# A change to a kernel

A Trainium2 kernel in raw Bass. Each change is traced through the code before it is run; then its result is given, and at the end why.

## The inputs

From the reference program:

~~~python
D_MODEL = 2048
BATCH = 1
SEQ = 256
DEPTH = 1
N_MIXERS = 3
EPS = 1e-6
PLE_DIM = 256
D_FF = -(-8 * D_MODEL // (3 * 256)) * 256
SB_HEAD_DIM = 128
SB_HEADS = D_MODEL // SB_HEAD_DIM
Q_BLOCK = 128
S5_GROUP = 16
S5_GROUPS = D_MODEL // S5_GROUP
S5_STATE = 64
S5_CHUNK = 128
ML_HEADS = 8
ML_QK_DIM = D_MODEL // ML_HEADS // 2
ML_V_DIM = D_MODEL // ML_HEADS
ML_NQK = ML_HEADS * ML_QK_DIM
ML_IN = 2 * ML_NQK + 2 * D_MODEL + 2 * ML_HEADS
ML_CHUNK = 128
N_SB = (DEPTH + 2) // N_MIXERS
N_S5 = (DEPTH + 1) // N_MIXERS
N_ML = DEPTH // N_MIXERS
kernel_name = "hybrid_sb_s5_mlstm_trunk"
_drawn_inputs = setup_inputs
def setup_inputs(seed: int = 0) -> dict:
    key = jax.random.key(seed)
    ks = iter(jax.random.split(key, 40))
    def nrm(shape, scale):
        return jax.random.normal(next(ks), shape, jnp.float32) * scale
    D = D_MODEL
    G, P, GS = S5_GROUPS, S5_STATE, S5_GROUP
    n_idx = jnp.arange(P, dtype=jnp.float32)
    f_bias = jnp.linspace(3.0, 6.0, ML_HEADS, dtype=jnp.float32)
    return {
        "x": nrm((BATCH, SEQ, D), 1.0),
        "p": nrm((DEPTH, BATCH, SEQ, PLE_DIM), 1.0),
        "norm_mix": 1.0 + nrm((DEPTH, D), 0.02),
        "norm_ffn": 1.0 + nrm((DEPTH, D), 0.02),
        "sb_w_in": nrm((N_SB, D, 3 * D), D ** -0.5),
        "sb_q_gain": 1.0 + nrm((N_SB, SB_HEAD_DIM), 0.02),
        "sb_k_gain": 1.0 + nrm((N_SB, SB_HEAD_DIM), 0.02),
        "sb_w_out": nrm((N_SB, D, D), D ** -0.5),
        "s5_w_in": nrm((N_S5, D, D), D ** -0.5),
        "s5_lam_re": -0.5 * jnp.exp(nrm((N_S5, G, P), 0.05)),
        "s5_lam_im": math.pi * n_idx + nrm((N_S5, G, P), 0.05),
        "s5_log_dt": jax.random.uniform(next(ks), (N_S5, G), jnp.float32, math.log(1e-3), math.log(1e-1)),
        "s5_b_re": nrm((N_S5, G, P, GS), (2 * GS) ** -0.5),
        "s5_b_im": nrm((N_S5, G, P, GS), (2 * GS) ** -0.5),
        "s5_c_re": nrm((N_S5, G, GS, P), (2 * P) ** -0.5),
        "s5_c_im": nrm((N_S5, G, GS, P), (2 * P) ** -0.5),
        "s5_d": nrm((N_S5, G, GS), 1.0),
        "s5_w_glu": nrm((N_S5, D, D), D ** -0.5),
        "s5_w_out": nrm((N_S5, D, D), D ** -0.5),
        "ml_w_in": nrm((N_ML, D, ML_IN), D ** -0.5),
        "ml_gate_bias": jnp.concatenate([jnp.zeros((ML_HEADS,), jnp.float32), f_bias])[None, :] + nrm((N_ML, 2 * ML_HEADS), 0.1),
        "ml_head_gain": 1.0 + nrm((N_ML, ML_HEADS, ML_V_DIM), 0.02),
        "ml_w_out": nrm((N_ML, D, D), D ** -0.5),
        "ffn_w_gate": nrm((DEPTH, D, D_FF), D ** -0.5),
        "ffn_w_up": nrm((DEPTH, D, D_FF), D ** -0.5),
        "ffn_w_down": nrm((DEPTH, D_FF, D), D_FF ** -0.5),
        "ple_norm": 1.0 + nrm((DEPTH, D), 0.02),
        "ple_w_gate": nrm((DEPTH, D, D), D ** -0.5),
        "ple_w_proj": nrm((DEPTH, PLE_DIM, D), PLE_DIM ** -0.5),
    }
def setup_inputs(seed=0):
    import zlib
    import numpy as np
    out = dict(_drawn_inputs(seed))
    spreads = {}
    factors = {'norm_mix': 4.145, 'norm_ffn': 4.869, 'sb_q_gain': 8.0, 'sb_k_gain': 8.0, 'ple_norm': 8.0}
    for name, (base, spread) in spreads.items():
        noise = np.random.default_rng([zlib.crc32(name.encode()), seed]).standard_normal(out[name].shape)
        drawn = base * np.exp(spread * noise) if base else spread * noise
        out[name] = __import__('jax').numpy.asarray(drawn.astype(out[name].dtype))
    for name, factor in factors.items():
        out[name] = (out[name] * factor).astype(out[name].dtype)
    return out
~~~

## The kernel

This version passes the check below. Parts that the changes do not touch are left out, as marked.

~~~python
import itertools
from contextlib import ExitStack
import numpy as np
import concourse.bass as bass
from concourse import mybir
F32 = mybir.dt.float32
F32R = mybir.dt.float32r
ACT = mybir.ActivationFunctionType
ALU = mybir.AluOpType
AX_X = mybir.AxisListType.X
P = 128
NT = 512
# ... lines 13 to 17 left out
def trunk(nc, x_in, p_in, g_mix, g_ffn, w_in, g_q, g_k, w_o, w_gate, w_up, w_down, g_ple, w_pg, w_pp, out):
    _, SEQ, D = x_in.shape
    TB = SEQ // P
    KD = D // P
    FF = w_gate.shape[1]
# ... lines 23 to 25 left out
    HEADS = D // HD
    HG = NT // HD
    GROUPS = HEADS // HG
    XN = D // NT
    FN = FF // NT
    CB = NT // P
    assert TB == 2 and HD == P and D % NT == 0 and FF % NT == 0 and KP == 2 and KD == 16 and HG == 4
    D_UNITS = [[2 * i, 2 * i + 1] for i in range(KD // 2)]
    F_UNITS = ([[2 * i, 2 * i + 1] for i in range(6)] + [[c] for c in range(12, 16)]
               + [[2 * i, 2 * i + 1] for i in range(8, KF // 2)])
    G_UNITS = [[2 * i, 2 * i + 1] for i in range(5)] + [[c] for c in range(10, KD)]
    DU, FU, EU = len(D_UNITS), len(F_UNITS), len(G_UNITS) + 1
    AU = 3 * DU
    CU = 2 * DU
    B_HEAD = [(t, D_UNITS[u]) for t in range(2) for u in range(6)] + [(t, D_UNITS[u]) for t in range(2) for u in (6, 7)]
    BH = len(B_HEAD)
    B_END = [B_HEAD.index((t, D_UNITS[7])) for t in range(2)]
    assert all(n % RING == 0 for n in (AU, CU, FU, EU, BH, DU))
    A0 = 0
    B0 = A0 + GROUPS * AU
    B2 = B0 + BH
    C0 = B2 + (XN - 2) * DU
    D0 = C0 + FN * CU
    E0 = D0 + XN * FU
    TA, TBO = 0, 3 * GROUPS
    TC = TBO + XN
    TD = TC + 2 * FN
# ... lines 53 to 73 stand in the diff
        def row(name, shape, dt=F32, where=ctx):
            return where.enter_context(nc.sbuf_tensor(name, shape, dt, align_bytes=ROW))
        def sem(name):
            return ctx.enter_context(nc.semaphore(name))
        x = row("x", [P, TB, D])
        xT = [row("xT_hi", [P, KD, SEQ], F32R), row("xT_lo", [P, KD, SEQ], F32R)]
        pT = [row("pT_hi", [P, KP, SEQ], F32R), row("pT_lo", [P, KP, SEQ], F32R)]
        raw = row("raw", [P, RING, 2, NT])
        w_parts = [row("w_hi", [P, RING, 2, NT], F32R), row("w_lo", [P, RING, 2, NT], F32R)]
        stage = row("stage", [P, TB, NT])
        ident = row("ident", [P, P])
        junk = sb("junk", [P, NT])
        early = sb("early", [P, 1])
        gains = sb("gains", [P, 3 * KD + 2])
        MIX, FFN, PLE, QG, KG = 0, KD, 2 * KD, 3 * KD, 3 * KD + 1
# ... lines 89 to 99 left out
        with ExitStack() as attention:
            def at(name, shape, dt=F32):
                return sb(name, shape, dt, attention)
            def at_row(name, shape, dt=F32):
                return row(name, shape, dt, attention)
            oT = [at_row("oT_hi", [P, HEADS, SEQ], F32R), at_row("oT_lo", [P, HEADS, SEQ], F32R)]
            normed = at_row("normed", [P, TB, NT])
            qT = [at_row("qT_hi", [P, HG, SEQ], F32R), at_row("qT_lo", [P, HG, SEQ], F32R)]
            kT = [at_row("kT_hi", [P, HG, SEQ], F32R), at_row("kT_lo", [P, HG, SEQ], F32R)]
# ... lines 109 to 116 left out
            mix_rows = at_row("mix_rows", [KD, P])
            gain_rows = at_row("gain_rows", [2 * KD + 2, P])
            squares = at("squares", [P, TB, NT])
            softplus = at("softplus", [P, 3 * P])
            neg_log_1m = at("neg_log_1m", [P, 3 * P])
# ... lines 122 to 128 stand in the diff
        T = [ctx.enter_context(nc.psum_tensor(f"T{i}", [P, 2, SEQ], F32)) for i in range(2)]
        O = T[1]
        landed = [sem(f"landed{s}") for s in range(RING)]
        hi_ready = sem("hi_ready")
        lo_ready = sem("lo_ready")
        unit_used = sem("unit_used")
        half_done = sem("half_done")
        acc_free = [[sem(f"acc_free{i}{tb}") for tb in range(TB)] for i in range(2)]
# ... lines 137 to 140 left out
        zeroed = sem("zeroed")
        consts_ready = sem("consts_ready")
        parts_ready = sem("parts_ready")
        gains_turned = sem("gains_turned")
        gains_ready = sem("gains_ready")
# ... lines 146 to 154 stand in the diff
        squares_ready = sem("squares_ready")
        head_ssq_ready = sem("head_ssq_ready")
        head_scale_ready = sem("head_scale_ready")
        z_ready = sem("z_ready")
        act_step = sem("act_step")
# ... lines 160 to 177 left out
        def left(eng, pair, tiles):
            for tb in range(TB):
                eng.wait_ge(acc_free[pair][tb], tiles)
        def rounds_of_set(k):
            return SETS0_T0 + k + 1, SETS0_T1 + k + 1
# ... lines 183 to 186 left out
        def _(sp):
            def load(U, u, blocks, columns):
                n = len(blocks)
                if not isinstance(U, int) or U >= RING:
                    sp.wait_ge(lo_ready, U - RING + 1)
                src = columns[blocks[0] * P:(blocks[0] + n) * P, :].rearrange("(k p) n -> p k n", p=P)
                sp.dma_start(raw[:, slot(u), 0:n, :], src).then_inc(landed[slot(u)], 16)
            def group(g, skip=0):
                for part in range(skip, 3):
                    columns = w_in[:, part * D:(part + 1) * D][:, bass.ts(g, NT)]
                    for u in range(DU):
                        load(A0 + g * AU + part * DU + u, part * DU + u, D_UNITS[u], columns)
# ... lines 199 to 234 left out
        def _(pool):
# ... lines 236 to 248 left out
            def inverse_root(r, ms, n, step):
                t = newton[:, 0:n]
                pool.wait_ge(pool_step, step)
                pool.tensor_tensor(r, ms, minus_half[:, 0:n], ALU.pow).then_inc(pool_step, 1)
                pool.wait_ge(pool_step, step + 1)
                pool.tensor_tensor(t, r, r, ALU.mult).then_inc(pool_step, 1)
                pool.wait_ge(pool_step, step + 2)
                pool.tensor_tensor(t, t, ms, ALU.mult).then_inc(pool_step, 1)
                pool.wait_ge(pool_step, step + 3)
                pool.tensor_scalar(t, t, -0.5, 1.5, ALU.mult, ALU.add).then_inc(pool_step, 1)
                pool.wait_ge(pool_step, step + 4)
                pool.tensor_tensor(r, r, t, ALU.mult).then_inc(pool_step, 1)
            NORM_STEPS = 8
            HEAD_STEPS = 9
            def norm(which, step):
                pool.wait_ge(x_ssq_ready, XN * TB * (which + 1))
                pool.tensor_tensor(pair_sum[:, :, :], x_ssq[:, 0:2, :], x_ssq[:, 2:4, :], ALU.add).then_inc(pool_step, 1)
                pool.wait_ge(pool_step, step + 1)
                pool.tensor_tensor(mean_sq[:, :], pair_sum[:, 0, :], pair_sum[:, 1, :], ALU.add).then_inc(pool_step, 1)
                pool.wait_ge(pool_step, step + 2)
                pool.tensor_scalar(mean_sq[:, :], mean_sq[:, :], 1.0 / D, EPS, ALU.mult, ALU.add).then_inc(pool_step, 1)
                inverse_root(rstd[:, :], mean_sq[:, :], TB, step + 3)
                pool.wait_ge(pool_step, step + 8)
                pool.tensor_tensor(rstd2[:, :], rstd[:, :], rstd[:, :], ALU.mult).then_inc(rstd_ready, 1)
            def head_norm(n, scale, step, pair_before, tiles_before):
                pool.wait_ge(head_ssq_ready, n + 1)
                pool.wait_ge(rstd_ready, 1)
                for tb in range(TB):
                    part = slice(tb * HG, (tb + 1) * HG)
                    pool.tensor_scalar(head_ms[:, part], head_ssq[:, part], rstd2[:, tb:tb + 1], 1.0 / HD,
                                       ALU.mult, ALU.mult).then_inc(pool_step, 1)
                pool.wait_ge(pool_step, step + 2)
                pool.tensor_scalar(head_ms[:, :], head_ms[:, :], EPS, 1.0, ALU.add, ALU.mult).then_inc(pool_step, 1)
                inverse_root(head_r[:, :], head_ms[:, :], HALF_MS, step + 3)
                pool.wait_ge(pool_step, step + 8)
                left(pool, pair_before, tiles_before)
                for tb in range(TB):
                    part = slice(tb * HG, (tb + 1) * HG)
                    last = pool.tensor_scalar(head_scale[:, part], head_r[:, part], rstd[:, tb:tb + 1], scale,
                                              ALU.mult, ALU.mult)
                    last.then_inc(pool_step if tb == 0 else head_scale_ready, 1)
            def store_x(t, pair, tiles):
                left(pool, pair, tiles)
                pool.tensor_copy(x[:, :, bass.ts(t, NT)], stage[:, :, :]).then_inc(x_stored, 1)
# ... lines 293 to 299 left out
            for t in range(XN):
                store_x(t, *B_LEFT[t])
            norm(1, heads_end)
            with nc.Fori(0, XN, engines=[mybir.EngineType.Pool], hint_back_edge=True) as t:
                store_x(t, 0, D_P0 + t + 1)
            norm(2, heads_end + NORM_STEPS)
        @block.scalar
        def _(act):
# ... lines 308 to 310 left out
            def hi(U, u, n):
                act.wait_ge(landed[slot(u)], 16 * (U // RING + 1) if isinstance(U, int) else U * (16 // RING) + 16 - slot(u) * (16 // RING))
                if not isinstance(U, int) or U >= RING:
                    act.wait_ge(unit_used, U - RING + 1)
                act.activation(w_parts[0][:, slot(u), 0:n, :], raw[:, slot(u), 0:n, :], ACT.Copy).then_inc(hi_ready, 1)
            def turn_x(r):
                act.wait_ge(T_ready, r + 1)
                for k in range(2):
                    c = 2 * r + k
                    last = act.activation(xT[0][:, c, :], T[r % 2][:, k, :], ACT.Copy, scale=gains[:, MIX + c:MIX + c + 1])
                last.then_inc(turned_hi, 1)
            def turn_tile(t, gain, k):
                for b in range(2):
                    act.wait_ge(T_ready, SETS0 + 2 * k + b + 1)
                    for i in range(2):
                        c = t * CB + 2 * b + i
# ... lines 327 to 332 stand in the diff
                    act.wait_ge(x_ssq_ready, done * TB + tb)
                    act.activation(junk[:, :], stage[:, tb, :], ACT.Square,
                                   accum_out=x_ssq[:, bass.ds(t, 1), tb:tb + 1].rearrange("p a b -> p (a b)")).then_inc(x_ssq_ready, 1)
            def square_heads(U, tile, n, pair):
                act.wait_ge(head_ssq_ready, n)
                act.wait_ge(half_done, tile + 1)
                act.activation(squares[:, 0, :], acc[pair][0][:, :], ACT.Square)
                act.wait_ge(unit_used, U + 1)
                act.activation(squares[:, 1, :], acc[pair][1][:, :], ACT.Square).then_inc(squares_ready, 1)
            def turn_heads(to, gain, r, pair_of_heads):
                act.wait_ge(T_ready, X_ROUNDS + r + 1)
                act.activation(to[0][:, 2 * pair_of_heads:2 * pair_of_heads + 2, :], T[0][:, :, :], ACT.Copy,
                               scale=gains[:, gain:gain + 1]).then_inc(turned_hi, 1)
            def keep_v(g, U):
                for tb in range(TB):
                    if tb == 0:
                        act.wait_ge(half_done, 3 * g + 3)
                    else:
                        act.wait_ge(unit_used, U + 1)
                    act.activation(v[0][:, tb, :], acc[0][tb][:, :], ACT.Copy, scale=rstd[:, tb:tb + 1]).then_inc(v_hi_ready, 1)
            def softplus_of(h):
# ... lines 354 to 357 left out
                act.activation(softplus[:, :], softplus[:, :], ACT.Exp, scale=-1.0).then_inc(act_step, 1)
                act.wait_ge(act_step, 2 * h + 2)
                act.activation(softplus[:, :], softplus[:, :], ACT.Ln, bias=1.0).then_inc(softplus_ready, 1)
            def weights_of(h, i):
# ... lines 362 to 364 left out
                act.activation(weight_parts[i % 2][0][:, :], weight[i][:, :], ACT.Copy).then_inc(weight_hi_ready, 1)
            def keep_o(h):
                act.wait_ge(o_ready, h + 1)
                act.activation(oT[0][:, bass.ds(h, 1), :].rearrange("p a s -> p (a s)"), O[:, 0, :], ACT.Copy).then_inc(oT_hi_ready, 1)
# ... lines 369 to 376 left out
            def group(g, first=False):
                U0 = A0 + g * AU
                for u in range(AU):
# ... lines 380 to 382 left out
                    hi(U0 + u, u, 2)
                    if first and u == DU:
                        act.wait_ge(T_ready, X_ROUNDS)
                        act.activation(pT[0][:, :, :], T[0][:, :, :], ACT.Copy).then_inc(turned_hi, 1)
# ... lines 387 to 392 left out
                    for part, (to, gain) in enumerate(((qT, QG), (kT, KG))):
                        end = (part + 1) * DU - 1
                        if u == end + 3:
                            square_heads(U0 + end, 3 * g + part, 2 * g + part, part)
                        if u == end + 8:
                            turn_heads(to, gain, 4 * g + 2 * part, 0)
                        if u == min(end + 10, AU - 1):
                            turn_heads(to, gain, 4 * g + 2 * part + 1, 1)
            group(0, first=True)
            with nc.Fori(1, GROUPS, engines=[mybir.EngineType.Activation], hint_back_edge=True) as g:
                group(g)
            for u, (t, blocks) in enumerate(B_HEAD):
                hi(B0 + u, u, len(blocks))
# ... lines 406 to 437 stand in the diff
                        if first:
# ... lines 439 to 445 stand in the diff
                            else:
                                act.wait_ge(unit_used, U0 + DU)
                            act.activation(stage[:, tb, :], acc[0][tb][:, :], ACT.Sigmoid,
                                           scale=rstd[:, tb:tb + 1]).then_inc(sig_ready, 1)
            gate_up(0, first=True)
            with nc.Fori(1, FN, engines=[mybir.EngineType.Activation], hint_back_edge=True) as j:
                gate_up(j)
            def down(n, first=False):
                for u in range(FU):
# ... lines 455 to 464 stand in the diff
            def gate_out(n, U):
                act.wait_ge(rstd_ready, 3)
                act.wait_ge(x_stored, 2 * XN)
                act.wait_ge(T_ready, SETS0 + 2 * E_SET + 2)
                act.wait_ge(x_final, n * TB)
                for tb in range(TB):
                    if tb == 0:
                        act.wait_ge(half_done, TE + 2 * n + 1)
                    else:
                        act.wait_ge(unit_used, U + 1)
                    act.activation(stage[:, tb, :], acc[0][tb][:, :], ACT.Sigmoid,
                                   scale=rstd[:, tb:tb + 1]).then_inc(acc_free[0][tb], 1)
            def store_out(n):
                for tb in range(TB):
                    act.wait_ge(x_final, n * TB + tb + 1)
                    act.dma_start(out[0, tb * P:(tb + 1) * P, :][:, bass.ts(n, NT)],
                                  x[:, tb, bass.ts(n, NT)]).then_inc(out_done, 16)
            def embed(n, first=False):
                U0 = E0 + n * EU
                for u in range(EU):
                    hi(U0 + u, u, len(G_UNITS[u]) if u < EU - 1 else KP)
                    if first and u == 3:
                        square_tile(XN - 1, 0, E_P0, 3 * XN - 1)
                    if first and u == 5:
                        turn_tile(XN - 1, PLE, E_SET)
# ... lines 490 to 496 left out
            gate_out(XN - 1, E0 + XN * EU - 2)
# ... lines 498 to 500 left out
        def _(dve):
            def lo(U, u, n):
                dve.wait_ge(hi_ready, U + 1)
                dve.tensor_tensor(w_parts[1][:, slot(u), 0:n, :], raw[:, slot(u), 0:n, :],
                                  w_parts[0][:, slot(u), 0:n, :].bitcast(F32), ALU.subtract).then_inc(lo_ready, 1)
            def turn_block(c, gain, b, k):
# ... lines 507 to 511 left out
            def turn_tile(t, gain, k):
                for b in range(2):
                    dve.wait_ge(turned_hi, SETS0 + 2 * k + b + 1)
                    turn_block(t * CB + 2 * b, gain, b, 0)
                    turn_block(t * CB + 2 * b + 1, gain, b, 1).then_inc(T_free[b], 1)
# ... lines 517 to 521 left out
            def norm_heads(n, pair, rounds):
                dve.wait_ge(head_scale_ready, n + 1)
                dve.wait_ge(T_ready, X_ROUNDS + rounds)
                for tb in range(TB):
                    factor = head_scale[:, tb * HG:(tb + 1) * HG].unsqueeze(2).broadcast_to([P, HG, HD])
                    dve.tensor_tensor(normed[:, tb, :].rearrange("p (h d) -> p h d", d=HD),
                                      acc[pair][tb][:, :].rearrange("p (h d) -> p h d", d=HD),
                                      factor, ALU.mult).then_inc(acc_free[pair][tb], 1)
            def turn_heads(to, gain, r, pair_of_heads):
                part = slice(2 * pair_of_heads, 2 * pair_of_heads + 2)
                dve.wait_ge(turned_hi, X_ROUNDS + r + 1)
                dve.scalar_tensor_tensor(out=to[1][:, part, :], in0=T[0][:, :, :], scalar=gains[:, gain:gain + 1],
                                         in1=to[0][:, part, :].bitcast(F32), op0=ALU.mult,
                                         op1=ALU.subtract).then_inc(T_free[0], 1)
            def keep_v(g):
                for tb in range(TB):
                    dve.wait_ge(v_hi_ready, TB * g + tb + 1)
                    dve.scalar_tensor_tensor(out=v[1][:, tb, :], in0=acc[0][tb][:, :], scalar=rstd[:, tb:tb + 1],
                                             in1=v[0][:, tb, :].bitcast(F32), op0=ALU.mult,
                                             op1=ALU.subtract).then_inc(acc_free[0][tb], 1)
            def log_terms(h, i):
# ... lines 543 to 547 left out
                dve.scalar_tensor_tensor(out=weight[i][:, :], in0=Z[:, 0:3 * P], scalar=0.0, in1=softplus[:, :],
                                         op0=ALU.min, op1=ALU.subtract).then_inc(z_free, 1)
# ... lines 550 to 552 left out
                dve.tensor_tensor(neg[1][:, :], neg_log_1m[:, :], neg[0][:, :].bitcast(F32),
                                  ALU.subtract).then_inc(neg_lo_ready, 1)
            def exponent(h, i):
                dve.wait_ge(rest_ready, h + 1)
                dve.wait_ge(z_free, h + 1)
                dve.tensor_tensor(weight[i][:, :], weight[i][:, :], R[:, 0:3 * P], ALU.subtract).then_inc(exponent_ready, 1)
            def weights_lo(h, i):
                dve.wait_ge(weight_hi_ready, h + 1)
                parts = weight_parts[i % 2]
                dve.tensor_tensor(parts[1][:, :], weight[i][:, :], parts[0][:, :].bitcast(F32),
                                  ALU.subtract).then_inc(weight_lo_ready, 1)
            def keep_o(h):
                dve.wait_ge(oT_hi_ready, h + 1)
                dve.tensor_tensor(oT[1][:, bass.ds(h, 1), :].rearrange("p a s -> p (a s)"), O[:, 0, :],
                                  oT[0][:, bass.ds(h, 1), :].rearrange("p a s -> p (a s)").bitcast(F32),
                                  ALU.subtract).then_inc(oT_ready, 1)
# ... lines 569 to 578 left out
            def group(g, first=False):
                U0 = A0 + g * AU
                for u in range(AU):
                    if first and u < DU:
                        dve.wait_ge(turned_hi, u + 1)
                        turn_block(2 * u, MIX, u % 2, 0)
                        turn_block(2 * u + 1, MIX, u % 2, 1).then_inc(T_free[u % 2], 1)
                    lo(U0 + u, u, 2)
                    if first and u == DU + 1:
                        dve.wait_ge(gains_turned, 2)
                        dve.tensor_copy(gains[:, KD:], Z[:, KD:3 * KD + 2]).then_inc(gains_ready, 1)
                        dve.wait_ge(gains_ready, 2)
                    if first and u == DU:
                        dve.wait_ge(turned_hi, X_ROUNDS)
                        dve.tensor_tensor(pT[1][:, :, :], T[0][:, :, :], pT[0][:, :, :].bitcast(F32),
                                          ALU.subtract).then_inc(T_free[0], 1)
# ... lines 595 to 600 left out
                    if first and 1 <= u <= DU:
# ... lines 602 to 606 left out
                        dve.tensor_tensor_reduce(junk[:, :], part, part, 1.0, 0.0, ALU.mult, ALU.add,
# ... lines 608 to 612 left out
                    for part, (to, gain) in enumerate(((qT, QG), (kT, KG))):
                        end = (part + 1) * DU - 1
                        if u == end + 3:
                            sum_heads(2 * g + part)
                        if u == end + 6:
                            norm_heads(2 * g + part, part, 4 * g + 2 * part)
                        if u == end + 8:
                            turn_heads(to, gain, 4 * g + 2 * part, 0)
                        if u == min(end + 10, AU - 1):
                            turn_heads(to, gain, 4 * g + 2 * part + 1, 1)
            dve.wait_ge(gains_turned, 1)
            dve.tensor_copy(gains[:, 0:KD], Z[:, 0:KD]).then_inc(gains_ready, 1)
            dve.wait_ge(gains_ready, 1)
# ... lines 626 to 633 stand in the diff
                    if tb == 0:
                        dve.wait_ge(half_done, tile + 1)
                    else:
                        dve.wait_ge(unit_used, U + 1)
                    dve.tensor_tensor(stage[:, tb, :], acc[pair][tb][:, :], x[:, tb, bass.ts(t, NT)],
                                      ALU.add).then_inc(acc_free[pair][tb], 1)
            for u, (t, blocks) in enumerate(B_HEAD):
                lo(B0 + u, u, len(blocks))
# ... lines 642 to 679 stand in the diff
                    dve.wait_ge(acc_free[0][tb], C_P0 + j + 1)
                    if tb == 0:
                        dve.wait_ge(half_done, TC + 2 * j + 2)
                    else:
                        dve.wait_ge(unit_used, U + 1)
                    dve.tensor_tensor(stage[:, tb, :], stage[:, tb, :], acc[1][tb][:, :], ALU.mult).then_inc(acc_free[1][tb], 1)
            def gate_up(j, first=False):
                U0 = C0 + j * CU
                for u in range(CU):
# ... lines 689 to 699 stand in the diff
                        for tb in range(TB):
                            dve.wait_ge(sig_ready, TB * j + tb + 1)
                            dve.scalar_tensor_tensor(out=stage[:, tb, :], in0=acc[0][tb][:, :], scalar=rstd2[:, tb:tb + 1],
                                                     in1=stage[:, tb, :], op0=ALU.mult, op1=ALU.mult).then_inc(acc_free[0][tb], 1)
            gate_up(0, first=True)
            with nc.Fori(1, FN, engines=[mybir.EngineType.DVE], hint_back_edge=True) as j:
                gate_up(j)
            def down(n, first=False):
                for u in range(FU):
                    lo(D0 + n * FU + u, u, len(F_UNITS[u]))
                    if u == 1:
# ... lines 711 to 721 stand in the diff
            def add_embedding(n, U):
                for tb in range(TB):
                    dve.wait_ge(acc_free[0][tb], E_P0 + n + 1)
                    if tb == 0:
                        dve.wait_ge(half_done, TE + 2 * n + 2)
                    else:
                        dve.wait_ge(unit_used, U + 1)
                    dve.tensor_tensor(stage[:, tb, :], stage[:, tb, :], acc[1][tb][:, :], ALU.mult).then_inc(acc_free[1][tb], 1)
                    dve.wait_ge(acc_free[1][tb], E_P1 + n + 1)
                    part = x[:, tb, bass.ts(n, NT)]
                    dve.tensor_tensor(part, part, stage[:, tb, :], ALU.add).then_inc(x_final, 1)
            def embed(n, first=False):
                U0 = E0 + n * EU
                for u in range(EU):
# ... lines 736 to 742 stand in the diff
                        turn_tile(XN - 1, PLE, E_SET)
            embed(0, first=True)
            with nc.Fori(1, XN, engines=[mybir.EngineType.DVE], hint_back_edge=True) as n:
                embed(n)
            add_embedding(XN - 1, E0 + XN * EU - 1)
        @block.tensor
        def _(pe):
            TERMS = ((0, 0), (0, 1), (1, 0))
            def products(U, u, parts, blocks, pair, start, stop, before):
                pe.wait_ge(lo_ready, U + 1)
                for tb in range(TB):
                    if start:
                        pe.wait_ge(acc_free[pair][tb], before)
                    for i, c in enumerate(blocks):
                        for n, (a, w) in enumerate(TERMS):
                            last = pe.matmul(acc[pair][tb][:, :], parts[a][:, c, tb * P:(tb + 1) * P],
                                             w_parts[w][:, slot(u), i, :],
                                             start=(start and i == 0 and n == 0),
                                             stop=(stop and i == len(blocks) - 1 and n == 2))
                    if tb == TB - 1:
                        last.then_inc(unit_used, 1)
                    elif stop:
                        last.then_inc(half_done, 1)
            def turn(b, source, pairs, before):
                pe.wait_ge(T_free[b], before)
                for k in range(2):
                    for tb in range(TB):
                        last = pe.transpose(T[b][:, k, tb * P:(tb + 1) * P],
                                            source[:, tb, (pairs + k) * P:(pairs + k + 1) * P], ident[:, :])
                last.then_inc(T_ready, 1)
            def turn_stage(k, *stages):
                for pair, tiles in stages:
                    left(pe, pair, tiles)
                turn(0, stage, 0, SETS0_T0 + k)
                turn(1, stage, 2, SETS0_T1 + k)
            def three(out_ap, stationary, moving, start, stop):
                for n, (a, b) in enumerate(TERMS):
                    last = pe.matmul(out_ap, stationary[a], moving[b], start=(start and n == 0),
                                     stop=(stop and n == 2), skip_group_check=True)
                return last
            def scores(h, i, g):
                left_T0 = (X_ROUNDS + 1) // 2 + 4 * (g + 1)
                pe.wait_ge(T_free[0], left_T0)
# ... lines 786 to 793 left out
            def rest(h, i):
                pe.wait_ge(neg_lo_ready, h + 1)
                pe.wait_ge(exponent_ready, h)
                for n, part in enumerate(neg_parts[i % 2]):
                    pe.matmul(R[:, 0:3 * P], later[:, :], part[:, :], start=(n == 0), stop=False)
                    last = pe.matmul(R[:, P:2 * P], ones[:, :], part[:, 2 * P:3 * P], start=False, stop=(n == 1))
                last.then_inc(rest_ready, 1)
# ... lines 801 to 824 left out
            def group(g, first=False):
                U0 = A0 + g * AU
                for u in range(AU):
                    part, k = divmod(u, DU)
                    if first and u < DU:
# ... lines 830 to 834 left out
                        pe.wait_ge(T_free[u % 2], u // 2 + 1)
# ... lines 836 to 839 left out
                    for i in range(2):
                        for m in range(2):
                            if u == (i + 1) * DU + 4 + 2 * m:
                                left(pe, i, (A_P0 + 2 * g, A_P1 + g)[i] + 1)
                                turn(0, normed, 2 * m, (X_ROUNDS + 1) // 2 + 4 * g + 2 * i + m)
                    before = A_P1 + g if part == 1 else A_P0 + 2 * g + part // 2
                    products(U0 + u, u, xT, D_UNITS[k], part % 2, k == 0, k == DU - 1, before)
# ... lines 847 to 858 left out
            with nc.Fori(1, GROUPS, engines=[mybir.EngineType.PE], hint_back_edge=True) as g:
                group(g)
            for u, (t, blocks) in enumerate(B_HEAD):
                attend(u, GROUPS - 1, B_EVERY)
                if blocks[-1] >= HEADS - HG:
# ... lines 864 to 882 stand in the diff
                gate_up(j)
# ... lines 884 to 894 stand in the diff
                down(n)
            def embed(n, first=False):
                for u in range(EU):
                    U = E0 + n * EU + u
                    if first and u == 2:
                        turn_stage(E_SET, (0, E_P0))
# ... lines 901 to 907 stand in the diff
            embed(0, first=True)
            with nc.Fori(1, XN, engines=[mybir.EngineType.PE], hint_back_edge=True) as n:
                embed(n)
_INS = ["x", "p", "norm_mix", "norm_ffn", "sb_w_in", "sb_q_gain", "sb_k_gain", "sb_w_out",
# ... lines 912 to 928 left out
~~~

## The check

Each version is built for the chip and then run in the instruction-level simulator with its race detector on. The run must end, and the outputs must be finite and agree with the reference within bounds. A version can fail by a data race, a semaphore race, a deadlock, NaN or inf, wrong values, a read of memory that it has not written, or a refusal by the build. The simulator fills memory that was never written with NaN and refuses most reads of bytes that still belong to an earlier tile.

## Change 1, to the kernel above

~~~diff
--- before.py
+++ after.py
@@ -53,21 +53,24 @@
     TE = TD + XN
     A_P0, A_P1 = 0, 0
     B_P0, B_P1 = 2 * GROUPS, GROUPS
-    C_P0, C_P1 = B_P0 + XN - 1, B_P1 + 1
+    C_P0, C_P1 = B_P0 + 2, B_P1 + 2
     D_P0 = C_P0 + FN
     E_P0, E_P1 = D_P0 + XN, C_P1 + FN
     X_ROUNDS = KD // 2 + 1
-    B_LEFT = [(0, B_P0 + 1), (1, B_P1 + 1), (0, B_P0 + 2), (0, B_P0 + 3)]
+    B_LEFT = [(0, B_P0 + 1), (1, B_P1 + 1), (0, B_P0 + 2), (1, B_P1 + 2)]
     SETS0 = X_ROUNDS + 4 * GROUPS
     SETS0_T0, SETS0_T1 = (X_ROUNDS + 1) // 2 + 4 * GROUPS, X_ROUNDS // 2
-    C_SET, D_SET, E_SET = XN - 1, XN, 2 * XN - 1
+    C_SET, E_SET = 0, 1
+    LAST = XN - 1
+    F_TURN, H_TURN, P_TURN = 0, LAST, LAST + FN
     A_EVERY, B_EVERY = 3, 2
     R_AT, W_AT = 3, 6
     Q = 32
     QN = P // Q
-    HID_AT, HID_UNITS = 2, 5
-    quadrants = list(itertools.product(range(QN), range(QN)))
-    HID_TURNS = [quadrants[i * QN * QN // HID_UNITS:(i + 1) * QN * QN // HID_UNITS] for i in range(HID_UNITS)]
+    QUADRANTS = list(itertools.product(range(QN), range(QN)))
+    TURN_AT, TURN_UNITS = 2, 5
+    TURN_HI, TURN_LO = TURN_AT + TURN_UNITS + 1, TURN_AT + TURN_UNITS + 2
+    B_ADD, B_TURN, B_UNITS, B_HI, B_LO = (0, 5, 11), (1, 7, 13), 4, (5, 11, 17), (6, 12, 18)
     with ExitStack() as ctx:
         def sb(name, shape, dt=F32, where=ctx):
             return where.enter_context(nc.sbuf_tensor(name, shape, dt, align_bytes=32))
@@ -122,7 +125,7 @@
             weight = [at(f"weight{i}", [P, 3 * P]) for i in range(HG)]
             masks = at("masks", [P, 3, P])
         hT = [row("hT_hi", [P, KF, SEQ], F32R), row("hT_lo", [P, KF, SEQ], F32R)]
-        hid = row("hid", [P, CB, SEQ])
+        side = row("side", [P, CB, SEQ])
         acc = [[ctx.enter_context(nc.psum_tensor(f"acc{i}{tb}", [P, NT], F32)) for tb in range(TB)] for i in range(2)]
         Z = ctx.enter_context(nc.psum_tensor("Z", [P, NT], F32))
         R = ctx.enter_context(nc.psum_tensor("R", [P, NT], F32))
@@ -146,9 +149,9 @@
         T_ready = sem("T_ready")
         T_free = [sem("T_free0"), sem("T_free1")]
         turned_hi = sem("turned_hi")
-        hid_ready = sem("hid_ready")
-        hid_hi_ready = sem("hid_hi_ready")
-        hT_ready = sem("hT_ready")
+        side_ready = sem("side_ready")
+        side_hi_ready = sem("side_hi_ready")
+        side_lo_ready = sem("side_lo_ready")
         x_ssq_ready = sem("x_ssq_ready")
         rstd_ready = sem("rstd_ready")
         pool_step = sem("pool_step")
@@ -327,6 +330,13 @@
                         last = act.activation(xT[0][:, bass.ds(c, 1), :].rearrange("p a s -> p (a s)"), T[b][:, i, :], ACT.Copy,
                                               scale=gains[:, bass.ds(gain + c, 1)])
                     last.then_inc(turned_hi, 1)
+            def side_hi(k, t, gain):
+                act.wait_ge(side_ready, k + 1)
+                for i in range(CB):
+                    c = t * CB + i
+                    last = act.activation(xT[0][:, bass.ds(c, 1), :].rearrange("p a s -> p (a s)"), side[:, i, :], ACT.Copy,
+                                          scale=gains[:, bass.ds(gain + c, 1)])
+                last.then_inc(side_hi_ready, 1)
             def square_tile(t, pair, tiles, done):
                 left(act, pair, tiles)
                 for tb in range(TB):
@@ -406,32 +416,28 @@
                 if u == 1:
                     keep_v(GROUPS - 1, B0 - 1)
                 attend(u, GROUPS - 1, B_EVERY)
-            for u in range(DU):
+            for u in range(2 * DU):
                 hi(B2 + u, u, 2)
-                for t in range(2):
-                    end = B_END[t] - BH
-                    if u == end + 4:
+                for t in range(LAST):
+                    if u == B_ADD[t] + 1:
                         square_tile(t, *B_LEFT[t], XN + t)
-                    if u == end + 6:
-                        turn_tile(t, FFN, t)
-            for u in range(DU):
-                hi(B2 + DU + u, u, 2)
-                if u == 3:
-                    square_tile(2, *B_LEFT[2], XN + 2)
-                if u == 5:
-                    turn_tile(2, FFN, 2)
+                    if u == B_HI[t]:
+                        side_hi(F_TURN + t, t, FFN)
             def hidden_hi(j):
-                act.wait_ge(hid_ready, j + 1)
-                act.activation(hT[0][:, bass.ds(j * CB, CB), :], hid[:, :, :], ACT.Copy).then_inc(hid_hi_ready, 1)
+                act.wait_ge(side_ready, H_TURN + j + 1)
+                act.activation(hT[0][:, bass.ds(j * CB, CB), :], side[:, :, :], ACT.Copy).then_inc(side_hi_ready, 1)
             def gate_up(j, first=False):
                 U0 = C0 + j * CU
                 for u in range(CU):
                     hi(U0 + u, u, 2)
+                    for t in range(LAST):
+                        if first and u == B_HI[t] - 2 * DU:
+                            side_hi(F_TURN + t, t, FFN)
                     if first and u == 3:
-                        square_tile(XN - 1, *B_LEFT[XN - 1], 2 * XN - 1)
+                        square_tile(LAST, *B_LEFT[LAST], 2 * XN - 1)
                     if first and u == 5:
-                        turn_tile(XN - 1, FFN, XN - 1)
-                    if not first and u == HID_AT + HID_UNITS:
+                        turn_tile(LAST, FFN, C_SET)
+                    if not first and u == TURN_HI:
                         hidden_hi(j - 1)
                     if u == DU + 2:
                         act.wait_ge(rstd_ready, 2)
@@ -439,7 +445,7 @@
                             act.wait_ge(T_ready, SETS0 + 2 * C_SET + 2)
                             act.wait_ge(x_stored, XN)
                         else:
-                            act.wait_ge(hid_ready, j)
+                            act.wait_ge(side_ready, H_TURN + j)
                         for tb in range(TB):
                             if tb == 0:
                                 act.wait_ge(half_done, TC + 2 * j + 1)
@@ -455,10 +461,11 @@
                     hi(D0 + n * FU + u, u, len(F_UNITS[u]))
                     if u == 3 and not first:
                         square_tile(n - 1, 0, D_P0 + n, 2 * XN + n - 1)
-                    if first and u == HID_AT + HID_UNITS:
-                        hidden_hi(FN - 1)
-                    if not first and u == 5:
-                        turn_tile(n - 1, PLE, D_SET + n - 1)
+                    if u == TURN_HI:
+                        if first:
+                            hidden_hi(FN - 1)
+                        else:
+                            side_hi(P_TURN + n - 1, n - 1, PLE)
             down(0, first=True)
             with nc.Fori(1, XN, engines=[mybir.EngineType.Activation], hint_back_edge=True) as n:
                 down(n)
@@ -626,8 +633,9 @@
             group(0, first=True)
             with nc.Fori(1, GROUPS, engines=[mybir.EngineType.DVE], hint_back_edge=True) as g:
                 group(g)
-            def add_residual(t, tile, U, pair, k, stores):
+            def add_residual(t, tile, U, pair, k, sides, stores):
                 dve.wait_ge(T_ready, SETS0 + 2 * k)
+                dve.wait_ge(side_ready, sides)
                 dve.wait_ge(x_stored, stores)
                 dve.wait_ge(x_ssq_ready, (stores + XN) * TB)
                 for tb in range(TB):
@@ -642,38 +650,45 @@
                 if u == 1:
                     keep_v(GROUPS - 1)
                 attend(u, GROUPS - 1, B_EVERY)
-            for u in range(DU):
+            def turn_side(k, i, n, pair, tiles):
+                if i == 0:
+                    left(dve, pair, tiles)
+                    dve.wait_ge(side_lo_ready, k)
+                for a, b in QUADRANTS[i * QN * QN // n:(i + 1) * QN * QN // n]:
+                    last = dve.transpose(
+                        side[b * Q:(b + 1) * Q, :, :].rearrange("p c (t s) -> p t c s", t=TB)[:, :, :, a * Q:(a + 1) * Q],
+                        stage[a * Q:(a + 1) * Q, :, :].rearrange("p t (c s) -> p t c s", s=P)[:, :, :, b * Q:(b + 1) * Q])
+                if i == n - 1:
+                    last.then_inc(side_ready, 1)
+            def side_lo(k, t, gain):
+                dve.wait_ge(side_hi_ready, k + 1)
+                for i in range(CB):
+                    c = t * CB + i
+                    last = dve.scalar_tensor_tensor(
+                        out=xT[1][:, bass.ds(c, 1), :].rearrange("p a s -> p (a s)"), in0=side[:, i, :],
+                        scalar=gains[:, bass.ds(gain + c, 1)],
+                        in1=xT[0][:, bass.ds(c, 1), :].rearrange("p a s -> p (a s)").bitcast(F32),
+                        op0=ALU.mult, op1=ALU.subtract)
+                last.then_inc(side_lo_ready, 1)
+            def tiles_of_b(step):
+                for t in range(LAST):
+                    if step == B_LO[t]:
+                        side_lo(F_TURN + t, t, FFN)
+                    if step == B_ADD[t]:
+                        add_residual(t, TBO + t, (B0 + B_END[0], B0 + B_END[1], B2 + DU - 1)[t], B_LEFT[t][0], 0, F_TURN + t, t)
+                    if B_TURN[t] <= step < B_TURN[t] + B_UNITS:
+                        turn_side(F_TURN + t, step - B_TURN[t], B_UNITS, *B_LEFT[t])
+            for u in range(2 * DU):
                 lo(B2 + u, u, 2)
-                for t in range(2):
-                    end = B_END[t] - BH
-                    if u == end + 3:
-                        add_residual(t, TBO + t, B2 + end, t, t, t)
-                    if u == end + 6:
-                        turn_tile(t, FFN, t)
-            for u in range(DU):
-                lo(B2 + DU + u, u, 2)
-                if u == 1:
-                    add_residual(2, TBO + 2, B2 + DU - 1, 0, 2, 2)
-                if u == 5:
-                    turn_tile(2, FFN, 2)
-            def turn_hidden(j, u):
-                for a, b in HID_TURNS[u - HID_AT]:
-                    if (a, b) == (0, 0):
-                        for tb in range(TB):
-                            dve.wait_ge(acc_free[1][tb], C_P1 + j + 1)
-                    last = dve.transpose(
-                        hid[b * Q:(b + 1) * Q, :, :].rearrange("p c (t s) -> p t c s", t=TB)[:, :, :, a * Q:(a + 1) * Q],
-                        stage[a * Q:(a + 1) * Q, :, :].rearrange("p t (c s) -> p t c s", s=P)[:, :, :, b * Q:(b + 1) * Q])
-                    if (a, b) == (QN - 1, QN - 1):
-                        last.then_inc(hid_ready, 1)
+                tiles_of_b(u)
             def hidden_lo(j):
-                dve.wait_ge(hid_hi_ready, j + 1)
-                dve.tensor_tensor(hT[1][:, bass.ds(j * CB, CB), :], hid[:, :, :],
-                                  hT[0][:, bass.ds(j * CB, CB), :].bitcast(F32), ALU.subtract).then_inc(hT_ready, 1)
+                dve.wait_ge(side_hi_ready, H_TURN + j + 1)
+                dve.tensor_tensor(hT[1][:, bass.ds(j * CB, CB), :], side[:, :, :],
+                                  hT[0][:, bass.ds(j * CB, CB), :].bitcast(F32), ALU.subtract).then_inc(side_lo_ready, 1)
             def hidden(j, u):
-                if HID_AT <= u < HID_AT + HID_UNITS:
-                    turn_hidden(j, u)
-                if u == HID_AT + HID_UNITS + 1:
+                if TURN_AT <= u < TURN_AT + TURN_UNITS:
+                    turn_side(H_TURN + j, u - TURN_AT, TURN_UNITS, 1, C_P1 + j + 1)
+                if u == TURN_LO:
                     hidden_lo(j)
             def times_up(j, U):
                 for tb in range(TB):
@@ -689,11 +704,13 @@
                     lo(U0 + u, u, 2)
                     if u == 1:
                         if first:
-                            add_residual(XN - 1, TBO + XN - 1, C0 - 1, 0, XN - 1, XN - 1)
+                            add_residual(LAST, TBO + LAST, C0 - 1, B_LEFT[LAST][0], C_SET, F_TURN + LAST, LAST)
                         else:
                             times_up(j - 1, U0 - 1)
+                    if first:
+                        tiles_of_b(2 * DU + u)
                     if first and u == 5:
-                        turn_tile(XN - 1, FFN, XN - 1)
+                        turn_tile(LAST, FFN, C_SET)
                     if not first:
                         hidden(j - 1, u)
                     if u == DU + 2:
@@ -711,11 +728,14 @@
                         if first:
                             times_up(FN - 1, D0 - 1)
                         else:
-                            add_residual(n - 1, TD + n - 1, D0 + n * FU - 1, 0, D_SET + n - 1, XN + n - 1)
+                            add_residual(n - 1, TD + n - 1, D0 + n * FU - 1, 0, C_SET + 1, P_TURN + n - 1, XN + n - 1)
                     if first:
                         hidden(FN - 1, u)
-                    elif u == 5:
-                        turn_tile(n - 1, PLE, D_SET + n - 1)
+                    else:
+                        if TURN_AT <= u < TURN_AT + TURN_UNITS:
+                            turn_side(P_TURN + n - 1, u - TURN_AT, TURN_UNITS, 0, D_P0 + n)
+                        if u == TURN_LO:
+                            side_lo(P_TURN + n - 1, n - 1, PLE)
             down(0, first=True)
             with nc.Fori(1, XN, engines=[mybir.EngineType.DVE], hint_back_edge=True) as n:
                 down(n)
@@ -736,7 +756,7 @@
                     lo(U0 + u, u, len(G_UNITS[u]) if u < EU - 1 else KP)
                     if u == 1:
                         if first:
-                            add_residual(XN - 1, TD + XN - 1, E0 - 1, 0, E_SET, 2 * XN - 1)
+                            add_residual(XN - 1, TD + XN - 1, E0 - 1, 0, E_SET, P_TURN + LAST, 2 * XN - 1)
                         else:
                             add_embedding(n - 1, U0 - 1)
                     if first and u == 5:
@@ -864,19 +884,20 @@
                     pe.wait_ge(oT_ready, blocks[-1] + 1)
                 products(B0 + u, u, oT, blocks, t, blocks[0] == 0, blocks[-1] == KD - 1, (B_P0, B_P1)[t])
             for n in range(XN - 2):
+                pair, tiles = B_LEFT[n + 2]
                 for u in range(DU):
-                    if n == 0 and u in (0, 2):
-                        turn_stage(u // 2, B_LEFT[u // 2])
-                    if n == 1 and u == 2:
-                        turn_stage(2, B_LEFT[2])
-                    products(B2 + n * DU + u, u, oT, D_UNITS[u], 0, u == 0, u == DU - 1, B_P0 + 1 + n)
+                    products(B2 + n * DU + u, u, oT, D_UNITS[u], pair, u == 0, u == DU - 1, tiles - 1)
             def gate_up(j, first=False):
                 for u in range(CU):
                     part, k = divmod(u, DU)
                     if first and u == 2:
-                        turn_stage(C_SET, B_LEFT[XN - 1])
+                        turn_stage(C_SET, B_LEFT[LAST])
                     if first and part == 0:
-                        pe.wait_ge(T_free[k % 2], rounds_of_set(k // 2)[k % 2])
+                        t = D_UNITS[k][-1] // CB
+                        if t < LAST:
+                            pe.wait_ge(side_lo_ready, F_TURN + t + 1)
+                        else:
+                            pe.wait_ge(T_free[k % 2], rounds_of_set(C_SET)[k % 2])
                     products(C0 + j * CU + u, u, xT, D_UNITS[k], part, k == 0, k == DU - 1, (C_P0, C_P1)[part] + j)
             gate_up(0, first=True)
             with nc.Fori(1, FN, engines=[mybir.EngineType.PE], hint_back_edge=True) as j:
@@ -884,11 +905,9 @@
             def down(n, first=False):
                 for u in range(FU):
                     if first and u == 0:
-                        pe.wait_ge(hT_ready, FN - 1)
+                        pe.wait_ge(side_lo_ready, H_TURN + FN - 1)
                     if first and F_UNITS[u][0] == KF - CB:
-                        pe.wait_ge(hT_ready, FN)
-                    if not first and u == 2:
-                        turn_stage(D_SET + n - 1, (0, D_P0 + n))
+                        pe.wait_ge(side_lo_ready, H_TURN + FN)
                     products(D0 + n * FU + u, u, hT, F_UNITS[u], 0, u == 0, u == FU - 1, D_P0 + n)
             down(0, first=True)
             with nc.Fori(1, XN, engines=[mybir.EngineType.PE], hint_back_edge=True) as n:
@@ -901,7 +920,10 @@
                     if u < EU - 1:
                         if first:
                             t, b = divmod(G_UNITS[u][-1] // 2, 2)
-                            pe.wait_ge(T_free[b], rounds_of_set(D_SET + t)[b])
+                            if t < LAST:
+                                pe.wait_ge(side_lo_ready, P_TURN + t + 1)
+                            else:
+                                pe.wait_ge(T_free[b], rounds_of_set(E_SET)[b])
                         products(U, u, xT, G_UNITS[u], 0, u == 0, u == EU - 2, E_P0 + n)
                     else:
                         products(U, u, pT, list(range(KP)), 1, True, True, E_P1 + n)
~~~

### Trace

1. The diff, hunk by hunk.
 - Constants: tile 3 of the output projection moves to acc pair 1. `C_P0`, `C_P1`, `B_LEFT`, the set numbers, the side numbers and the `B_*` steps change.
 - Memory and semaphores: `hid` becomes `side`, same shape. `side_ready`, `side_hi_ready` and `side_lo_ready` replace the hid/hT ones.
 - ACT: new `side_hi`; B steps in one loop of 16; `side_hi` in the first gate_up and in `down`; `hidden_hi` one unit later.
 - DVE: `add_residual` gains `sides`; new `turn_side`, `side_lo`, `tiles_of_b`; the `down` and `embed` calls change.
 - PE: `turn_stage` is kept only for the last tile of each phase; waits on T_free or hT_ready become `side_lo_ready`.

2. Numbers. D=2048, SEQ=256, FF=5632, so KD=16, XN=4, GROUPS=4, FN=11, KF=44, DU=8, FU=24, EU=12, CU=16, BH=16. The U−3 distances below use RING=4, which fits the divisibility assert; its line is left out. B0=96, B2=112, C0=128, D0=304, E0=400. B_END=[13,15]. TBO=12, TC=16, TD=38. X_ROUNDS=9, SETS0=25, SETS0_T0=21, SETS0_T1=4.

3. Accumulator counts. `B_P0`=8, `B_P1`=4, and `B_LEFT` = (0,9),(1,5),(0,10),(1,6). PE uses `before = tiles - 1`: tile 2 waits acc_free[0]≥9 and tile 3 waits acc_free[1]≥5. `add_residual` for t=0,1,2,3 raises pair 0 to 9, pair 1 to 5, pair 0 to 10, pair 1 to 6. Phase C starts at `C_P0`=10, `C_P1`=6, which agrees. After 11 trips they are 21 and 17: `D_P0`=21, `E_P1`=17. After four down tiles `E_P0`=25. All agree. half_done follows PE's finishing order t0 (unit 109), t1 (111), t2 (119), t3 (127), matching `TBO + t` and the U tuple (B0+13, B0+15, B2+7) and C0-1.

4. Side counts. F turns are 0..2, H turns 3..13, P turns 14..16. Each semaphore has one incrementing engine (DVE, ACT, DVE) in that order. `turn_side` waits `side_lo_ready ≥ k`; the k-th consumer, `side_lo` or `hidden_lo`, has itself waited on `side_hi_ready`, so both readers of the old `side` are finished. RAW is covered by `side_ready ≥ k+1` on ACT, then `side_hi_ready ≥ k+1` on DVE. In a loop trip n=2 of `down`, k=15: the wait of 15 is met by P turn 14. No wait can be met by a foreign increment.

5. B steps on DVE. Step 0 adds t0; steps 1–4 turn it; step 5 adds t1; step 6 `side_lo(0)`; steps 7–10 turn t1; 11 adds t2; 12 `side_lo(1)`; 13–16 turn t2; 18 `side_lo(2)`. Is stage overwritten too early at step 5? The add waits `side_ready ≥ 1` (transposes), `x_stored ≥ 1` (Pool) and `x_ssq_ready ≥ 10` (ACT squares at step 1: 8→10). At step 11 the values are 2, 2, 12. At gate_up u=1 they are 3, 3, 14; square of t2 is at ACT step 12 and the last turn at step 16 (u=0). All stage readers are covered. The transposes' own RAW on stage is covered by `left(dve, pair, tiles)`, since each add increments acc_free.

6. Could these orders deadlock? ACT step 5 needs side_ready 1 from DVE step 4, which needs only hi(B2+4), issued earlier. DVE step 6 needs ACT step 5. DVE step 5 needs Pool's first store and ACT step 1. Step 11 needs unit_used≥120, while `lo` has reached unit 123. PE unit 120 (pair 1) needs the step-5 add; DVE reaches step 8 for that unit's `lo` anyway. PE unit 112 needs the step-0 add, which waits only for unit 109. No cycle.

7. First gate_up. PE's k=0..1 needs side_lo_ready 1, k=2..3 needs 2, k=4..5 needs 3, k=6..7 needs T_free ≥22 and ≥5. Before k=2 PE runs `turn_stage(C_SET, (1,6))`, waiting for the DVE add at u=1, which needs unit 127 only. ACT `side_hi(2)` at u=1 (17−16) precedes DVE u=2 (step 18). PE k=4 is not needed by ACT hi at u≤5, which asks units up to U0+1. ACT and DVE `turn_tile` at u=5 use T_ready 26, 27 and turned_hi 26, 27; turned_hi stood at 9+16=25. This closes.

8. Is T[1], which is also O, free for that turn? `T_free[1] ≥ 4` alone does not say so, but PE has passed `oT_ready` up to 16 in B_HEAD, whose increment is DVE's read of O after ACT's. Closed.

9. Does `side` alias live data? `hT` and `side` come after the `attention` stack closes, so they may reuse its bytes, and `side` is now written in B, while PE still reads oT for tiles 2 and 3. oT is the first attention allocation, 2·16·256·4 = 32768 bytes. hT comes first and takes 2·44·256·4 = 90112, so on stack allocation `side` begins beyond oT. It may cover the tail: weights, masks and the like (lines 109–116 are left out). Their last uses feed the head outputs; PE unit 109 waits oT_ready for head 15, and the step-0 add waits `unit_used ≥ 110`. So the tail is dead before the step-1 transposes. hT itself is still first written in gate_up(1), after B.

10. xT overwrite. F writes follow side_ready, hence unit_used≥110; the A products, its last readers, ended at unit 95. P writes start in down(1) after unit_used≥D0+24; C readers ended earlier. Embed: c=0..11 waits side_lo_ready 15..17, c≥12 waits rounds_of_set(1) = (23,6). T_ready for E is 28, 29 and `gate_out` waits 29. Consistent.

11. H and P turns. Gate_up j: `times_up(j-1)` at u=1, turns at 2..6, hi at 8, lo at 9, sigmoid at 10 with side_ready ≥ 3+j, the count after turn j−1. Slices for 5 units are 0,3,6,9,12,16 and for 4 units 0,4,8,12,16, so all 16 blocks are written. PE down waits 13 at u=0 and 14 at block 40 (u=22); hidden_lo(10) is at DVE u=9. In down(n) the add waits side_ready 14+n−1, x_stored 4+n−1, x_ssq 16+2(n−1); in embed 17, 7, 22. Each equals the produced count.

12. Legality. `side_hi` is a Copy with a [P,1] scale from SBUF. `side_lo` is a scalar_tensor_tensor with both SBUF inputs and the scalar starting at partition 0, one quadrant. The transposes have the 32×32 form of the removed hidden turn, and one SBUF input each. Size is unchanged. Values: hi rounds side·gain and lo is side·gain − hi, the same split as from PSUM; fp32 transposes move data only.

13. Weighing. No fault was found. The riskiest new access is the early write of `side` in B, closed by hT's preceding 90112 bytes and by `unit_used ≥ 110`; next is stage reuse, closed by `dve.wait_ge(side_ready, sides)`. What remains is the exact attention layout in lines not printed. The forecast is that the version passes.

Verdict before the run: it passes the check (chance of passing: 88 in 100).

### Result

The version passed the check. It also gave the right result on a Trainium2 chip.

## Why change 1 passed

A near version failed with a data race:

~~~text
RaceCondition: Single-core race (core 0)
WRITE(stage) without proper synchronization with prior op READ(stage) which is DVE instruction #317, but this WRITE is only synchronized with DVE instructions through #316.
Prior Instruction I-3176 : DVE StreamTranspose wait:S[acc_free01]>=9 out=[dt.float32@side_set:[[1024, 32], [128, 2], [256, 4], [1, 32]]] in=[dt.float32@stage_set:[[1024, 32], [128, 8], [1, 32]]] 
Current Instruction I-3204 : DVE TensorTensor wait:S[half_done]>=14 out=[dt.float32@stage_set:[[1024, 128], [1, 512]]] in=[dt.float32@acc10_set:[[512, 128], [1, 512]], dt.float32@x_set+512:[[4096, 128], [1, 512]]] op=AluOpType.add  update:S[acc_free10]++1
~~~

From that version to this one (the hunks that bear on the fault; 4 others are left out):

~~~diff
--- before.py
+++ after.py
@@ -634,6 +634,7 @@
             with nc.Fori(1, GROUPS, engines=[mybir.EngineType.DVE], hint_back_edge=True) as g:
                 group(g)
-            def add_residual(t, tile, U, pair, k, stores):
+            def add_residual(t, tile, U, pair, k, sides, stores):
                 dve.wait_ge(T_ready, SETS0 + 2 * k)
+                dve.wait_ge(side_ready, sides)
                 dve.wait_ge(x_stored, stores)
                 dve.wait_ge(x_ssq_ready, (stores + XN) * TB)
@@ -650,7 +651,8 @@
                     keep_v(GROUPS - 1)
                 attend(u, GROUPS - 1, B_EVERY)
-            def turn_side(i, n, pair, tiles):
+            def turn_side(k, i, n, pair, tiles):
                 if i == 0:
                     left(dve, pair, tiles)
+                    dve.wait_ge(side_lo_ready, k)
                 for a, b in QUADRANTS[i * QN * QN // n:(i + 1) * QN * QN // n]:
                     last = dve.transpose(
@@ -674,7 +676,7 @@
                         side_lo(F_TURN + t, t, FFN)
                     if step == B_ADD[t]:
-                        add_residual(t, TBO + t, (B0 + B_END[0], B0 + B_END[1], B2 + DU - 1)[t], B_LEFT[t][0], 0, t)
+                        add_residual(t, TBO + t, (B0 + B_END[0], B0 + B_END[1], B2 + DU - 1)[t], B_LEFT[t][0], 0, F_TURN + t, t)
                     if B_TURN[t] <= step < B_TURN[t] + B_UNITS:
-                        turn_side(step - B_TURN[t], B_UNITS, *B_LEFT[t])
+                        turn_side(F_TURN + t, step - B_TURN[t], B_UNITS, *B_LEFT[t])
             for u in range(2 * DU):
                 lo(B2 + u, u, 2)
~~~

The tightest place is the reuse of `stage`. At step 5 `add_residual` for t=1 overwrites it, after DVE's transposes of tile 0 at steps 1–4 have read it. `x_stored` ≥ 1 and `x_ssq_ready` ≥ 10 order that write only behind Pool's store and ACT's squares. DVE's own reads are covered by `dve.wait_ge(side_ready, sides)`, with `F_TURN + t` = 1; the last of the 16 transposes raises `side_ready`.

The near version lacked that line. Its message names the pair. The StreamTranspose I-3176 reads `stage` and carries `wait:S[acc_free01]>=9`, the count in `B_LEFT[0]`, so it is tile 0's turn. I-3204 adds `x_set+512` and `acc10_set` with `wait:S[half_done]>=14`, which is TBO+1+1, so it is tile 1's add. The message calls the read DVE instruction #317 and says the write is synchronized only through #316.

As the message shows, DVE's program order alone does not cover an earlier read by a DVE compute instruction: the overwrite needs a wait or an explicit drain that covers that read. The Trainium skill's VectorE page measures stale data for an unwaited read after a write, not for this write after a read. Harm on a chip was not run and looks unlikely.

`turn_side` likewise gained `dve.wait_ge(side_lo_ready, k)`, which guards `side` against DVE's own `side_lo` reads.

The trace in hindsight. The forecast was right. Step 5 decided it, with step 4 for `side`; step 13 names the near version's line, though it ranks the early write of `side` higher.

Step 6 is false in "waits only for unit 109": that add also waits for `T_ready` ≥ 25 and `x_ssq_ready` ≥ 8. Step 7 is false in "needs unit 127 only": that add also waits for `side_ready` ≥ 3, `x_stored` ≥ 3 and `x_ssq_ready` ≥ 14, as step 5 says, and for `T_ready` ≥ 25. Neither changes the verdict.

Step 2's RING=4 and step 9's attention layout rested on left-out lines. The simulator run settles both doubts for the check: no deadlock and no overlap fault. The chip run was right too.

To carry over. When a change moves a reader of a reused buffer onto the engine that next overwrites it, check that the overwrite waits on a semaphore raised after those reads, not only on the other engines' readers.
